# A change to a kernel

A Trainium2 kernel in raw Bass. Each change is traced through the code before it is run; then its result is given, and at the end why.

## The inputs

From the reference program:

~~~python
D_MODEL = 1024
BATCH = 1
SEQ = 512
DEPTH = 1
EPS = 1e-6
A_GROUPS = 8
A_GROUP_DIM = D_MODEL // A_GROUPS
A_WIDTH = A_GROUPS * A_GROUP_DIM
CHUNK = 128
B_HEADS = 8
B_HEAD_DIM = D_MODEL // 16
B_V_DIM = 2 * B_HEAD_DIM
QK_WIDTH = B_HEADS * 2 * B_HEAD_DIM
B_WIDTH = B_HEADS * B_V_DIM
Q_BLOCK = 128
IN_COLS = 2 * A_WIDTH + 2 * QK_WIDTH + B_WIDTH
N_GROUPS = 4
EXPERTS_PER_GROUP = 8
N_EXPERTS = N_GROUPS * EXPERTS_PER_GROUP
TOP_K = 2
D_EXPERT = D_MODEL // 4
MOE_BLOCK = 128
CHUNK_2 = 64
SB_BLOCK = 128
DN_HEADS = 4
DN_DK = 128
DN_DV = 128
DN_CONV = 4
SB_HEADS = 8
SB_DH = 64
DN_WIDTH = DN_HEADS * DN_DV
SB_WIDTH = SB_HEADS * SB_DH
N_BRANCH = 2
A_QKV1 = 2 * DN_HEADS * DN_DK + DN_WIDTH
A_Z1 = A_QKV1 + DN_WIDTH
A_B1 = A_Z1 + DN_HEADS
A_A1 = A_B1 + DN_HEADS
B_QKV1 = A_A1 + 3 * SB_WIDTH
B_Z1 = B_QKV1 + SB_WIDTH
G1 = B_Z1 + N_BRANCH * D_MODEL
PROJ_WIDTH = G1
_drawn_inputs = setup_inputs
def setup_inputs(seed=0):
    out = dict(first_inputs(seed))
    for name, value in second_inputs(seed + 1).items():
        if name != "x":
            out[name + "_2"] = value
    return out
def setup_inputs(seed=0):
    import zlib
    import numpy as np
    out = dict(_drawn_inputs(seed))
    spreads = {}
    factors = {'v_norm_g': 3.841,
     'b_s': 3.051,
     'q_norm_g': 4.395,
     'k_norm_g': 2.943,
     'lambda_k1': 5.281,
     'lambda_q2': 5.657,
     'sub_norm_g': 4.047,
     'b_gate': 3.865,
     'b_rg': 6.009,
     'b_re': 4.889,
     'norm_gain_2': 5.877,
     'b_gate_2': 8.0,
     'dn_out_gain_2': 8.0,
     'sb_q_gain_2': 8.0,
     'sb_k_gain_2': 8.0}
    for name, (base, spread) in spreads.items():
        noise = np.random.default_rng([zlib.crc32(name.encode()), seed]).standard_normal(out[name].shape)
        drawn = base * np.exp(spread * noise) if base else spread * noise
        out[name] = __import__('jax').numpy.asarray(drawn.astype(out[name].dtype))
    for name, factor in factors.items():
        out[name] = (out[name] * factor).astype(out[name].dtype)
    return out
~~~

## The kernel

This version passes the check below. Parts that the changes do not touch are left out, as marked.

~~~python
import collections
from contextlib import ExitStack
import concourse.bass as bass
import concourse.mybir as mybir
F32 = mybir.dt.float32
F32R = mybir.dt.float32r
I32 = mybir.dt.int32
U32 = mybir.dt.uint32
BF16 = mybir.dt.bfloat16
ALU = mybir.AluOpType
ACT = mybir.ActivationFunctionType
AX_X = mybir.AxisListType.X
MUL, ADD, SUB, MAX, MIN = ALU.mult, ALU.add, ALU.subtract, ALU.max, ALU.min
P = 128
BANKS = 8
BANK = 512
EPS = 1e-6
NEG = -1.0e30
class Signal:
    def __init__(self, sem, step=1):
        self.sem, self.step, self.count, self.at, self.counting = sem, step, 0, {}, True
    def mark(self, *event):
        self.count += self.step
        if event:
            assert self.counting or self.at[event] >= self.count, event
            if self.counting:
                self.at[event] = self.count
        return self.sem, self.step
    def also(self, *event):
        if self.counting:
            self.at[event] = self.count
# ... lines 32 to 39 left out
    def wait_ge(self, sem, value):
        if value > self.past.get(sem.name, 0):
            self.past[sem.name] = value
            self.e.wait_ge(sem, value)
# ... lines 44 to 53 left out
    def __exit__(self, *a):
        return False
class Banks:
    def __init__(self):
        self.of = {}
# ... lines 59 to 66 stand in the diff
def build(nc, x, norm1_g, w_in, v_norm_g, w_s, b_s, q_norm_g, k_norm_g, lambda_q1, lambda_k1,
          lambda_q2, lambda_k2, sub_norm_g, w_up_a, w_up_b, w_gate, b_gate, w_out, norm2_g, w_rg,
          b_rg, w_re, b_re, w1, w3, w2, norm_gain_2, w_in_2, b_gate_2, conv_w_2, a_log_2,
          dt_bias_2, dn_out_gain_2, sb_q_gain_2, sb_k_gain_2, w_up_a_2, w_up_b_2, w_out_2, out):
    ctx = ExitStack()
    sem = lambda name: ctx.enter_context(nc.semaphore(name))
    sb = lambda name, shape, dt=F32: ctx.enter_context(nc.sbuf_tensor(name, shape, dt))
    SEQ, D = x.shape[1], x.shape[2]
    NT = SEQ // P
    KD = D // P
    HB = 4
    UNIT = 2048
# ... lines 79 to 82 left out
    NG, NE = w_rg.shape[2], w_re.shape[2]
# ... lines 84 to 88 left out
    PAIRS = NE // 2
    COLS = PAIRS + EXTRA
    assert NE % (2 * NG) == 0 and 2 * CAP == P and COLS <= P
    DH, DK = a_log_2.shape[1], 128
# ... lines 93 to 104 left out
    with nc.sbuf_tensor("w_plain", [P, 2 * NS, UNIT], F32) as w_plain:
# ... lines 106 to 108 left out
    with nc.sbuf_tensor("h_plain", [P, 4, UNIT], F32) as h_plain:
        pass
    hthi = sb("hthi", [P, KD, SEQ], F32R)
    htlo = sb("htlo", [P, KD, SEQ], F32R)
    with nc.sbuf_tensor("y_plain", [P, 2, KD, SEQ], F32) as y_plain:
# ... lines 114 to 117 left out
    W = sb("work", [P, 4, UNIT])
    T = sb("scratch", [P, 5632])
# ... lines 120 to 125 left out
    mask = sb("mask", [P, 2, P], BF16)
    idx = sb("slot_tokens", [P, COLS], U32)
    PS = ctx.enter_context(nc.psum_tensor("PS", [P, BANKS, BANK], F32))
# ... lines 129 to 154 left out
    ident, ones, upper, vcols = const(P), const(P), const(P), const(P)
    level = [const(P) for _ in range(LEVELS)]
    same, causal = const(P), const(P)
    v_at, columns = [0], {}
# ... lines 159 to 161 left out
        columns[name] = vcols[:, at:at + n]
# ... lines 163 to 201 left out
    gq8 = {"q1": small(1), "q2": small(1)}
# ... lines 203 to 223 left out
    units, unit = [], {}
    def matrix(name, src, rows_, c0):
        unit[name] = len(units), rows_ // BANK
# ... lines 227 to 316 left out
    pe, ve, ac, po = (Signal(sem(f"{n}_done")) for n in ("tensor", "vector", "scalar", "pool"))
# ... lines 318 to 331 left out
    bank = Banks()
    def inside(*key):
        return PS[:, bank.of[key] if not pe.counting else 0, :]
    def emptied(key):
        done = ("out", *(key or ()))
        return ve[done] if done in ve.at else ac[done] if done in ac.at else (pe.sem, 0)
# ... lines 338 to 386 left out
    bat = T[0:NB, 3584:3584 + SEQ]
    ZA = m_all[:, 0:UNIT].rearrange("p (c n) -> p c n", c=HB)
    ZB = m_all[:, UNIT:2 * UNIT].rearrange("p (c n) -> p c n", c=HB)
    places = [T[:, n * BANK:(n + 1) * BANK] for n in range(11)]
    places += [W[:, 3, n * BANK:(n + 1) * BANK] for n in range(4)]
    places += [y_plain[:, a, n, :] for a in range(2) for n in range(KD)]
# ... lines 393 to 397 left out
    beside_sq = places[24].rearrange("p h n -> p (h n)")
    beside_nat = {"qb": raw[:, 1, :], "kb": raw[:, 2, :]}
    PAUSE = 5
    spread = lambda a, i: bc(by_tile(a, i), [P, DH, DK])
# ... lines 402 to 411 stand in the diff
    offs = {3: 0, 2: P, 1: 3 * P, 0: 6 * P}
    rounds = [((3, 2), 0, 3 * P), ((1,), 3 * P, 3 * P), ((0,), 6 * P, 4 * P)]
    sticks = [(pair, *r) for pair in range(SBH // 2) for r in rounds]
    STICKS, RING, STEEP = len(sticks), 3, 17.0
    SP_ = T[:, 0:4 * 10 * P].rearrange("p (b u n) -> p b u n", b=2, u=2)
    shares = [W[:, 3, 8 * P:14 * P], m_all[:, 0:6 * P], m_all[:, 6 * P:12 * P], W[:, 3, 0:8 * P]]
    shares = [a.rearrange("p (u n) -> p u n", u=2) for a in shares]
# ... lines 419 to 424 stand in the diff
    def tensor(e):
        on = Waits(e)
        def fresh(*key):
            bank.take(key)
            on.wait_ge(*emptied(bank.before[key]))
            return PS[:, bank.of[key], :]
        def turn(o, i):
            n = i.shape[0]
            return e.transpose(o, i, ident[0:n, 0:n])
        def passes(o, lh, ll, rh, rl, start, stop):
            e.matmul(o, lh, rh, start=start, stop=False)
            e.matmul(o, lh, rl, start=False, stop=False)
            return e.matmul(o, ll, rh, start=False, stop=stop)
        def normalise_by_tile(tag):
            on.wait_ge(*po["ident"])
            for k in range(KD):
                bank.take((tag, k))
            for i in range(NT):
                on.wait_ge(*(ve[tag, "xs", i] if i < NT - 1 else ac[tag, "xs", i]))
                for k in range(KD):
                    if i == 0:
                        on.wait_ge(*emptied(bank.before[tag, k]))
# ... lines 447 to 458 left out
        def router(i):
            of = slice(i * (NG + NE), (i + 1) * (NG + NE))
# ... lines 461 to 468 left out
        def halves(j):
            return (a.rearrange("p (k n) -> p k n", k=HB) for a in split_place(j))
        def part(name, b, kh, turned, hi, lo, ready=None, by_k=None):
            j0, n = unit[name, b]
            j, last = j0 + kh, kh == n - 1
            wh, wl = halves(j)
            for c in range(HB):
                cols, key = slice(c * P, c * P + P), (name, b, c)
# ... lines 477 to 479 left out
                for k in range(HB):
                    kk = kh * HB + k
                    on.wait_ge(*ve["lo", j])
                    if ready:
                        on.wait_ge(*ready)
                    if kh == 0 and k == 0:
                        on.wait_ge(*emptied(bank.before[key]))
                    if by_k:
                        on.wait_ge(*by_k(kk))
# ... lines 489 to 494 left out
                    if k == HB - 1 and last:
                        m.then_inc(*pe.mark(*key))
# ... lines 497 to 499 left out
                    elif k == HB - 1 and c == HB - 1:
                        m.then_inc(*pe.mark("unit", j))
                    yield
        def product(name, b, turned, hi, lo, ready=None, by_k=None, first=0):
# ... lines 504 to 506 left out
        def natural_in_steps(name, b, ready):
            j0, n = unit[name, b]
            parts = [tuple(halves(j0 + kh)) for kh in range(n)]
            kt = n * HB
            for c0 in range(0, HB, 2):
                for c in (c0, c0 + 1):
                    bank.take((name, b, c))
                for kh in range(n):
                    for c in (c0, c0 + 1):
                        cols, key = slice(c * P, c * P + P), (name, b, c)
                        wh, wl = parts[kh]
                        for k in range(HB):
                            kk = kh * HB + k
                            on.wait_ge(*ve["lo", j0 + kh])
                            on.wait_ge(*ready)
                            if kk == 0:
                                on.wait_ge(*emptied(bank.before[key]))
                            m = passes(PS[:, bank.of[key], :], hthi[:, kk, cols], htlo[:, kk, cols], wh[:, k, :],
                                       wl[:, k, :], kk == 0, kk == kt - 1)
                            if kk == kt - 1:
# ... lines 527 to 534 stand in the diff
        ps = fresh("vectors")
        e.transpose(ps[:, 0:P], vrows[:, :], ident).then_inc(*pe.mark("vectors"))
        bank.filled(("vectors",))
        normalise_by_tile("n1")
        h_ready = ve["out", "n1", KD - 1]
        for b in range(2):
            product("va", b, False, hthi, htlo, by_k=lambda k: ve["out", "n1", k])
            if b == 0:
                on.wait_ge(*po["spatial"])
                for half in range(2):
                    ps = fresh("wst", half)
                    for g in range(4):
                        m = turn(ps[:, g * P:g * P + P], wsn[:, half * 4 + g, :])
                    m.then_inc(*pe.mark("wst", half))
                    bank.filled(("wst", half))
                    ps = fresh("bsb", half)
                    on.wait_ge(*po["ones"])
# ... lines 552 to 556 left out
            for g in range(4):
                gg = b * 4 + g
                ps = fresh("z", gg)
                on.wait_ge(*ve["va", b, "normed"])
# ... lines 561 to 566 left out
        def turn_block(tag, b, src, ready):
            on.wait_ge(*ready)
            s = tiles(src)
            for c in range(HB):
                ps = fresh("turned", tag, b, c)
                for i in range(NT):
                    m = turn(ps[:, i * P:i * P + P], s[:, i, c * P:c * P + P])
                m.then_inc(*pe.mark("turned", tag, b, c))
                bank.filled(("turned", tag, b, c))
        def scores(b, n):
            h, i = steps[n]
            w = P * (i + 1)
            for c in range(2):
                ps = fresh("scores", b, n, c)
                on.wait_ge(*ac["out", "turned", "q", b, HB - 1])
                on.wait_ge(*ac["out", "turned", "k", b, HB - 1])
# ... lines 583 to 625 left out
        for half in range(2):
            product("q", half, False, hthi, htlo, h_ready, first=half)
            if half == 0:
# ... lines 629 to 631 left out
                e.matmul(ps[:, 0:1], ones[0:1, :], lam3[0:1, :], start=True, stop=True).then_inc(*pe.mark("nlam"))
# ... lines 633 to 660 left out
        ps = fresh("biases")
# ... lines 662 to 680 left out
        ps = fresh("rank")
# ... lines 682 to 684 left out
        e.matmul(rp, upper, both5, start=True, stop=False, skip_group_check=True)
# ... lines 686 to 690 left out
        ps = fresh("info")
# ... lines 692 to 696 left out
        ps = fresh("info weights")
# ... lines 698 to 733 left out
        def down(m):
            u, j = m % 2, unit["down", m][0]
            w = [raw_place(j + x).rearrange("p (k n) -> p k n", k=2) for x in range(2)]
            for half in range(2):
                ps = fresh("down", m, half)
                cols = slice(half * BANK, half * BANK + BANK)
# ... lines 740 to 766 left out
        with e.If(v):
# ... lines 768 to 771 left out
            for j in range(EXTRA):
# ... lines 773 to 786 left out
                for half in range(2):
                    cols = slice(half * BANK, half * BANK + BANK)
# ... lines 789 to 793 left out
        h_ready = ve["out", "n3", KD - 1]
# ... lines 795 to 809 left out
        ps = fresh("ba")
# ... lines 811 to 815 left out
        ps = fresh("dta")
# ... lines 817 to 821 left out
        ps = fresh("bat")
# ... lines 823 to 830 left out
        ps = fresh("sums")
# ... lines 832 to 861 left out
        def decays(i):
            on.wait_ge(*ve["GR", i])
            ps = fresh("decay", i)
            e.matmul(ps, ones, sets[i % 2][11].rearrange("p h n -> p (h n)"), start=True, stop=True).then_inc(
                *pe.mark("decay", i))
            bank.filled(("decay", i))
        def turn_weighted(i):
            on.wait_ge(*ve["kb", i])
            turn4(i, "kbT", heads(NAT[:, i, NH:2 * NH]))
        def delta_tile(i):
# ... lines 872 to 903 left out
            for c in range(2):
# ... lines 905 to 924 left out
                m.then_inc(*pe.mark(("qS", c), i))
# ... lines 926 to 937 left out
        def beside_steps():
            for name in ("qb", "kb"):
                yield from natural_in_steps(name, 0, h_ready)
# ... lines 941 to 946 left out
        for n, _ in enumerate(part("zb", 0, 1, True, hthi, htlo, h_ready)):
# ... lines 948 to 950 left out
        chains, beside = [chain(0), chain(1)], beside_steps()
        while chains:
            for c in list(chains):
                if next(c, "end") == "end":
                    chains.remove(c)
# ... lines 956 to 1008 stand in the diff
            on.wait_ge(*ac["out", "turned", "kb", 0, HB - 1])
            for j in blocks:
                o = offs[j] - at
                for u in range(2):
                    R = slice(64 * u, 64 * u + 64)
                    m = e.matmul(z[:, u, o:o + widths[j]], kS[R, pair, j * P:j * P + P], qS[R, pair, j * P:SEQ],
                                 start=len(blocks) == 1, stop=False, skip_group_check=True)
            on.wait_ge(*ve["tri"])
            for j in blocks:
                o = offs[j] - at
                for u in range(2):
                    m = e.matmul(z[:, u, o:o + P], mask[:, 0, :], mask[:, 1, :], start=False, stop=True, skip_group_check=True)
            m.then_inc(*pe.mark("stick", s))
        def stick_rest(s):
# ... lines 1023 to 1025 left out
            for j in blocks:
                o = offs[j] - at
                for j2 in range(j, NT):
                    for u in range(2):
                        m = e.matmul(z[:, u, o + (j2 - j) * P:o + widths[j]], tri if j2 == j else nones,
# ... lines 1031 to 1033 left out
        def stick_values(pair):
            b = out_bank(pair)
            on.wait_ge(*(emptied(before[b]) if pair < 2 else ve["out", "stick out", pair - 2]))
            on.wait_ge(*ac["out", "vb", 0, HB - 1])
            for s in (3 * pair + 2, 3 * pair + 1, 3 * pair):
                _, blocks, at, w = sticks[s]
                on.wait_ge(*ac["out", "stick", s])
                for j in reversed(blocks):
                    o = offs[j] - at
                    for u in range(2):
                        h, rows_ = 2 * pair + u, slice(SBD * u, SBD * u + SBD)
                        m = e.matmul(PS[rows_, b, j * P:SEQ], vS[:, j, h * SBD:(h + 1) * SBD],
# ... lines 1046 to 1053 stand in the diff
                stick_scores(s + 2)
            if s and s % 3 == 0:
# ... lines 1056 to 1064 stand in the diff
        for b in range(2):
            product("g2a", b, True, hthi, htlo, h_ready)
        for b in range(2):
            product("u2a", b, True, yhi[:, 0:4, :], ylo[:, 0:4, :], by_k=lambda k: ve["ya2", k])
        for b in range(2):
            product("g2b", b, True, hthi, htlo, h_ready)
        for b in range(2):
            product("u2b", b, True, yhi[:, 4:8, :], ylo[:, 4:8, :], by_k=lambda k: ve["yb2", k])
        for b in range(2):
            product("out", b, False, hthi, htlo, by_k=lambda k: ve["merged2", k])
    def vector(e):
        on = Waits(e)
        tt, ts, stt = e.tensor_tensor, e.tensor_scalar, e.scalar_tensor_tensor
        t_at[0] = TEMPORARIES
        next_unit = [0]
        def settle():
            on.wait_ge(*ve.now())
        def red(o, a, op, neg=False):
            return e.tensor_reduce(o, a, AX_X, op, negate=neg)
        def split():
            j = next_unit[0]
            next_unit[0] += 1
            hi, lo = split_place(j)
            on.wait_ge(*ac["hi", j])
            tt(lo, raw_place(j), as_f32(hi), SUB).then_inc(*ve.mark("lo", j))
        def mean_square(tag, n, count):
            ts(rms_tmp[:, 0:n], stat[tag][0], 1.0 / count, EPS, MUL, ADD).then_inc(*ve.mark("mean", tag))
# ... lines 1092 to 1104 left out
        def normalise(tag, gains, before=()):
# ... lines 1106 to 1110 left out
            for i in range(NT - 1):
                ts(xs[:, i, :], s[:, i, :], r[:, i:i + 1], None, MUL).then_inc(*ve.mark(tag, "xs", i))
# ... lines 1113 to 1115 left out
            for k in range(KD):
                on.wait_ge(*ac["hi", tag, k])
                stt(htlo[:, k, :], inside(tag, k), gains[:, k:k + 1], as_f32(hthi[:, k, :]), MUL,
                    SUB).then_inc(*ve.mark("out", tag, k))
        def group_norm(name, b, tag, dst, squares, width):
# ... lines 1121 to 1127 left out
            tt(d, d, bc(r, [P, n, width]), MUL).then_inc(*ve.mark(name, b, "normed"))
# ... lines 1129 to 1135 left out
        on.wait_ge(*ac["ba hi"])
        tt(wbal, wba, as_f32(wbah), SUB).then_inc(*ve.mark("ba split"))
        for b in range(2):
# ... lines 1139 to 1151 left out
            for g in range(4):
# ... lines 1153 to 1164 left out
                on.wait_ge(*ac["ya hi", gg])
                tt(ylo[:, gg, :], tmp, as_f32(yhi[:, gg, :]), SUB).then_inc(*ve.mark("ya", gg))
# ... lines 1167 to 1174 left out
        tt(lam3[0:1, :], lam2[0:1, 1:2], lam2[0:1, 0:1], SUB).then_inc(*ve.mark())
        settle()
        ts(lam3[0:1, :], lam3[0:1, :], -LAM_INIT, None, ADD).then_inc(*ve.mark("lam"))
# ... lines 1178 to 1303 left out
        def residual(b, c):
            cols = slice(b * BANK, b * BANK + BANK)
# ... lines 1306 to 1418 left out
        cur, step = 0, 1
        while step < NE:
# ... lines 1421 to 1423 left out
            cur, step = 1 - cur, 2 * step
# ... lines 1425 to 1459 left out
        for n in range(2):
            of = slice(n * NT, (n + 1) * NT)
# ... lines 1462 to 1517 left out
        with e.If(v):
# ... lines 1519 to 1521 left out
            for j in range(EXTRA):
# ... lines 1523 to 1533 left out
                for half in range(2):
                    cols = slice(half * BANK, half * BANK + BANK)
# ... lines 1536 to 1599 left out
        stt(gl, gl, -1.0, ea.unsqueeze(1).broadcast_to([P, NT, DH]), MUL, MUL).then_inc(*ve.mark("gl"))
        for n in range(2):
            part, tag = NAT[:, :, n * NH:(n + 1) * NH], f"len{n}"
            on.wait_ge(*ac["squares", tag])
            red(stat[tag][0], W[:, 3, :].rearrange("p (g d) -> p g d", d=DK), ADD).then_inc(*ve.mark("length", n))
            settle()
            r = inverse_rms(tag, N16, 1.0)
            if n == 0:
                settle()
                ts(r, r, DK ** -0.5, None, MUL).then_inc(*ve.mark())
            settle()
            for i in range(NT):
                v4 = heads(part[:, i, :])
                tt(v4, v4, bc(by_tile(r, i), [P, DH, DK]), MUL).then_inc(*ve.mark())
# ... lines 1614 to 1617 left out
        tt(edl, sums[:, N16:2 * N16], gc, SUB).then_inc(*ve.mark("edl"))
# ... lines 1619 to 1629 left out
        def weigh_turned(i):
# ... lines 1631 to 1633 left out
            tt(Kn, Kn, spread(betaf, i), MUL).then_inc(*ve.mark("kb", i))
            tt(Qn, Qn, spread(egc, i), MUL).then_inc(*ve.mark("qd", i))
        def differences(i):
            dec = sets[i % 2][5]
            on.wait_ge(*pe["decay", i])
            tt(dec, heads(inside("decay", i)), spread(gc, i), SUB).then_inc(*ve.mark("out", "decay", i))
            settle()
            ts(dec, dec, 0.0, None, MIN).then_inc(*ve.mark("dec", i))
        def delta_tile(i):
# ... lines 1643 to 1645 left out
            on.wait_ge(*pe["kk", i])
            on.wait_ge(*ac["decay", i])
            tt(MT, heads(inside("kk", i)), dec, MUL).then_inc(*ve.mark("out", "kk", i))
# ... lines 1649 to 1652 left out
            tt(TT, each(ident), BT, SUB).then_inc(*ve.mark("TT", i, 0))
# ... lines 1654 to 1660 left out
            for l in range(1, LEVELS):
# ... lines 1662 to 1671 left out
                if l < LEVELS - 1:
                    on.wait_ge(*pe[("TI", l), i])
                    settle()
                    tt(TI, TI, heads(inside(("TI", l), i)), SUB).then_inc(*ve.mark("out", ("TI", l), i))
                settle()
                tt(TT, TT, heads(inside(("TT", l), i)), SUB).then_inc(*ve.mark("TT", i, l))
# ... lines 1678 to 1682 left out
            for c in range(2):
                R = slice(64 * c, 64 * c + 64)
                on.wait_ge(*pe[("wS", c), i])
                if c:
                    on.wait_ge(*pe[("qS", 0), i])
                elif i:
                    on.wait_ge(*pe[("qS", 1), i - 1])
# ... lines 1690 to 1694 left out
                on.wait_ge(*pe[("qS", c), i])
# ... lines 1696 to 1700 left out
                ve.also("out", ("kv", c), i)
# ... lines 1702 to 1705 left out
        def chain(first):
            for i in range(first, NT, 2):
                for step in delta_tile(i):
                    while step == "state" and i and i - 1 not in finished:
                        yield
                    yield
                finished.add(i)
                ve.also("finished", i)
        def beside_steps():
# ... lines 1715 to 1721 stand in the diff
                    red(stat[name][0][:, c * SBH:(c + 1) * SBH], beside_sq.rearrange("p (g d) -> p g d", d=SBD),
# ... lines 1723 to 1729 stand in the diff
                d = beside_nat[name].rearrange("p (g d) -> p g d", d=SBD)
                on.wait_ge(*ac["out", name, 0, HB - 1])
# ... lines 1732 to 1738 stand in the diff
            weigh(i)
        for i in range(2):
            weigh_turned(i)
        split()
        for i in range(2):
            differences(i)
        silu_gate("zb", ZB)
        ve.also("tiles clear")
        chains, beside = [chain(0), chain(1)], beside_steps()
        while chains:
            for c in list(chains):
# ... lines 1750 to 1758 stand in the diff
        r = inverse_rms("dout", N16, DK)
        settle()
        for i in range(NT):
# ... lines 1762 to 1783 stand in the diff
            if pair > 1:
                on.wait_ge(*pe["rest", 3 * pair - 4])
            ts(SP_[:, pair % 2, :, at:at + w], stick_banks(s)[:, :, 0:w], STEEP, None, MIN).then_inc(
                *ve.mark("held", s))
        def stick_softplus(s):
            pair, blocks, at, w = sticks[s]
            sp = SP_[:, pair % 2, :, at:at + w]
            on.wait_ge(*ac["log part", s])
            tt(sp, stick_banks(s)[:, :, 0:w], sp, MAX).then_inc(*ve.mark("keep", s))
        def stick_out(pair):
            on.wait_ge(*pe["stick values", pair])
            if pair:
                on.wait_ge(*ac["yb2 hi", pair - 1])
                settle()
            tt(OUT_, PS[:, out_bank(pair), :], ZB[:, pair, :], MUL).then_inc(*ve.mark("out", "stick out", pair))
        def stick_low(pair):
            on.wait_ge(*ac["yb2 hi", pair])
            tt(ylo[:, 4 + pair, :], OUT_, as_f32(yhi[:, 4 + pair, :]), SUB).then_inc(*ve.mark("yb2", pair))
        def stick_clear(pair):
# ... lines 1803 to 1821 stand in the diff
            if s > 3 and s % 3 == 1:
                stick_out(s // 3 - 1)
        stick_out(SBH // 2 - 1)
        stick_low(SBH // 2 - 1)
        ve.also("stick end")
# ... lines 1827 to 1841 left out
        for b in range(2):
# ... lines 1843 to 1845 left out
            for c in range(HB):
                cols = slice(b * BANK, b * BANK + BANK)
                on.wait_ge(*pe["out", b, c])
                on.wait_ge(*x2_got["all"])
                tt(xw[:, c, cols], inside("out", b, c), xw[:, c, cols], ADD).then_inc(*ve.mark("result", b, c))
                ve.also("out", "out", b, c)
    def scalar(e):
        on = Waits(e)
        next_unit, table = [0], [None]
        def settle():
            on.wait_ge(*ac.now())
# ... lines 1857 to 1868 left out
        def split():
            j = next_unit[0]
            next_unit[0] += 1
            hi, _ = split_place(j)
            on.wait_ge(*raw_got[raw_slot[j]][j])
            if split_prior[j] is not None:
                on.wait_ge(*pe["unit", split_prior[j]])
            act(hi, raw_place(j), ACT.Copy).then_inc(*ac.mark("hi", j))
# ... lines 1877 to 1882 left out
        def normalise(tag, gains, ready, before=()):
            s = tiles(m_all[:, :])
            use(LOGS)
            for i in range(NT):
                on.wait_ge(*ready(i))
# ... lines 1888 to 1896 left out
            for k in range(KD):
                on.wait_ge(*pe[tag, k])
                act(hthi[:, k, :], inside(tag, k), ACT.Copy, scale=gains[:, k:k + 1]).then_inc(*ac.mark("hi", tag, k))
        def natural_block(name, b, dst, squares, free=()):
            for c in range(HB):
                o = tiles(dst)[:, c, :]
                on.wait_ge(*pe[name, b, c])
                for f in free:
                    on.wait_ge(*f)
                act(o, inside(name, b, c), ACT.Copy).then_inc(*ac.mark("out", name, b, c))
                if squares is not None:
                    settle()
                    act(tiles(squares)[:, c, :], o, ACT.Square).then_inc(*ac.mark())
            ac.also("squares", name, b)
# ... lines 1911 to 1917 left out
        act(wbah, wba, ACT.Copy).then_inc(*ac.mark("ba hi"))
        for b in range(2):
# ... lines 1920 to 1931 left out
            for g in range(4):
                gg = b * 4 + g
                on.wait_ge(*ve["gated", gg])
                act(yhi[:, gg, :], spat_tmp[:, g % 2, :], ACT.Copy).then_inc(*ac.mark("ya hi", gg))
# ... lines 1936 to 1948 left out
        def turn_block(tag, b, dst, gain, free):
            d = dst.rearrange("p (c n) -> p c n", c=HB)
            for c in range(HB):
                on.wait_ge(*pe["turned", tag, b, c])
                for f in free:
                    on.wait_ge(*f)
                act(d[:, c, :], inside("turned", tag, b, c), ACT.Copy, scale=gain).then_inc(
                    *ac.mark("out", "turned", tag, b, c))
# ... lines 1957 to 2192 left out
        act(beta, ba[:, :, 0:DH], ACT.Sigmoid).then_inc(*ac.mark("beta"))
# ... lines 2194 to 2200 left out
        act(ea, dta[:, DH:], ACT.Exp).then_inc(*ac.mark("softplus"))
# ... lines 2202 to 2233 left out
        def delta_tile(i):
# ... lines 2235 to 2252 left out
            for c in range(2):
# ... lines 2254 to 2260 left out
                on.wait_ge(*pe[("qS", c), i])
                act(Vn[R], heads(inside(("qS", c), i))[R], ACT.Copy).then_inc(*ac.mark("out", ("qS", c), i))
                yield
        finished = set()
        def chain(first):
            for i in range(first, NT, 2):
                for step in delta_tile(i):
                    while step == "state" and i and i - 1 not in finished:
                        yield
                    yield
                finished.add(i)
        def beside_steps():
            before = None
            for name in ("qb", "kb"):
# ... lines 2275 to 2281 stand in the diff
                    if before:
                        on.wait_ge(*ve[before])
                    else:
                        on.wait_ge(*ve["lo", LATE - 2])
                        on.wait_ge(*ve["tiles clear"])
                    before = "sums", name, c
# ... lines 2288 to 2298 stand in the diff
            turn_keys(i)
        split()
        for i in range(2):
            weighted(i)
        free = lambda c: ve["out", "za", 0, HB - 2 + c]
# ... lines 2304 to 2307 left out
        chains, beside = [chain(0), chain(1)], beside_steps()
        while chains:
            for c in list(chains):
                if next(c, "end") == "end":
                    chains.remove(c)
                next(beside, None)
        for _ in beside:
            pass
# ... lines 2316 to 2329 stand in the diff
            on.wait_ge(*ve["held", s])
            act(sp, sp, ACT.Exp).then_inc(*ac.mark())
            settle()
            act(sp, sp, ACT.Ln, bias=1.0).then_inc(*ac.mark("log part", s))
        def stick_shares(s):
            pair, blocks, at, w = sticks[s]
            on.wait_ge(*pe["rest", s])
            if s // 3 >= (2 if s % 3 == 0 else 1):
                on.wait_ge(*pe["stick values", s // 3 - (2 if s % 3 == 0 else 1)])
            act(shares_of(s)[:, :, 0:w], stick_banks(s)[:, :, 0:w], ACT.Exp).then_inc(*ac.mark("out", "stick", s))
        def stick_high(pair):
# ... lines 2341 to 2346 stand in the diff
            if s > 3 and s % 3 == 1:
# ... lines 2348 to 2354 stand in the diff
        for b in range(2):
            split()
        gates("g2b", bg2, KD, [ve["first merged"]])
        for k in range(KD):
            ac.also("merged2", "gate", k)
# ... lines 2360 to 2362 left out
    def gpsimd(e):
        on = Waits(e)
        def settle():
            on.wait_ge(*po.now())
        e.memset(ident, 0.0).then_inc(*po.mark())
        settle()
        e.affine_select(out=ident, in_=ident, compare_op=ALU.not_equal, fill=1.0, base=0, pattern=[[-1, P]],
                        channel_multiplier=1).then_inc(*po.mark("ident"))
        settle()
        e.memset(ones, 1.0).then_inc(*po.mark("ones"))
        settle()
        e.affine_select(out=upper, in_=ones, compare_op=ALU.is_gt, fill=0.0, base=0, pattern=[[1, P]],
                        channel_multiplier=-1).then_inc(*po.mark("upper"))
# ... lines 2376 to 2418 left out
        with e.If(v):
# ... lines 2420 to 2423 left out
            for j in range(EXTRA):
                if j:
                    more.wait_ge(*ov_y[j - 1])
                of = idx[:, PAIRS + j:PAIRS + j + 1]
# ... lines 2428 to 2439 left out
    def sync(e):
        on = Waits(e)
        def load(j):
# ... lines 2443 to 2456 left out
            elif MOE <= prior < TWO:
                on.wait_ge(*pe["unit", prior])
            elif prior < LATE <= j and s:
                on.wait_ge(*pe["turned", "kb" if s == 2 else "qb", 0, HB - 1])
            else:
                on.wait_ge(*ve["lo", prior])
# ... lines 2463 to 2525 left out
        for b in range(2):
            for c in range(HB):
                cols = slice(b * BANK, b * BANK + BANK)
# ... lines 2529 to 2559 left out
def kernel(**inputs):
# ... lines 2561 to 2565 left out
    for name in INPUTS:
        a = np.ascontiguousarray(inputs[name])
        arrays[f"in_{name}"] = a
        args.append(nc.dram_tensor(f"in_{name}", a.shape, mybir.dt.from_np(a.dtype),
                                   kind="ExternalInput").ap())
    shape = inputs["x"].shape
    args.append(nc.dram_tensor("result", shape, F32, kind="ExternalOutput").ap())
# ... lines 2573 to 2575 left out
~~~

## The check

Each version is built for the chip and then run in the instruction-level simulator with its race detector on. The run must end, and the outputs must be finite and agree with the reference within bounds. A version can fail by a data race, a semaphore race, a deadlock, NaN or inf, wrong values, a read of memory that it has not written, or a refusal by the build. The simulator fills memory that was never written with NaN and refuses most reads of bytes that still belong to an earlier tile. The race detector takes semaphore waits and drains, with what follows from them, as order. Queue order serves between TensorE's matmuls and transposes, except in the row-tile case below; on another engine it does not order a compute instruction's write after an earlier compute instruction's read, whatever the distance. It also counts as data races, when nothing orders them, two engines on one PSUM bank and 32-partition quadrant, reads included; two matmuls from different row tiles of one tiling mode into one bank and quadrant; and two Pool instructions in which different Q7 cores both read or both write the same 16 partitions, the cores being counted from each operand's start partition. A wait on an engine's compute instruction covers its earlier compute instructions. Most reads of SBUF or PSUM bytes last written under another tensor's name are refused, padding included.

## Change 1, to the kernel above

~~~diff
--- before.py
+++ after.py
@@ -59,8 +59,11 @@
         self.begin()
     def begin(self):
         self.full, self.inside, self.before = collections.deque(range(BANKS)), [None] * BANKS, {}
-    def take(self, key):
-        b = self.full.popleft()
+    def take(self, key, b=None):
+        if b is None:
+            b = self.full.popleft()
+        else:
+            self.full.remove(b)
         self.before[key], self.inside[b], self.of[key] = self.inside[b], key, b
     def filled(self, key):
         self.full.append(self.of[key])
@@ -402,10 +405,9 @@
     each = lambda a: a.unsqueeze(1).broadcast_to([P, DH, P])
     O = NAT[:, :, 2 * NH:3 * NH]
     sq_out = T[:, 0:UNIT]
-    tmp2 = T[:, UNIT:UNIT + 2 * BANK].rearrange("p (u n) -> p u n", u=2)
+    tmp2 = T[:, 2 * UNIT:2 * UNIT + 2 * BANK].rearrange("p (u n) -> p u n", u=2)
     SQ2 = T[:, 0:UNIT]
-    qS = W[:, 1, :].rearrange("p (c n) -> p c n", c=HB)
-    kS = W[:, 2, :].rearrange("p (c n) -> p c n", c=HB)
+    qS, kS = y_plain[:, 0, HB:, :], y_plain[:, 1, HB:, :]
     vS = tiles(W[:, 0, :])
     tri, nones = level[0], level[1]
     widths = [SEQ - P * j for j in range(NT)]
@@ -419,6 +421,7 @@
     shares_of = lambda s: shares[s // 3 % 2 if s % 3 == 0 else 1 + s % 3]
     OUT_ = T[:, 40 * P:40 * P + BANK]
     stick_banks = lambda s: PS[:, 2 * (s % RING):2 * (s % RING) + 2, :]
+    ring_banks = lambda s: (2 * (s % RING), 2 * (s % RING) + 1)
     out_bank = lambda pair: 2 * RING + pair % 2
     before = dict.fromkeys(range(BANKS))
     TEMPORARIES = t_at[0]
@@ -527,8 +530,9 @@
                                 m.then_inc(*pe.mark(*key))
                                 bank.filled(key)
                                 if c == HB - 1:
-                                    for unit_ in range(n):
-                                        pe.also("unit", j0 + unit_)
+                                    pe.also("unit", j0 + kh)
+                            elif c == HB - 1 and k == HB - 1:
+                                m.then_inc(*pe.mark("unit", j0 + kh))
                             yield
         on.wait_ge(*vec_got["all"])
         on.wait_ge(*po["ident"])
@@ -956,53 +960,42 @@
                 next(beside, None)
         for _ in beside:
             pass
-        def delta_output():
+        def turn_output(h):
             on.wait_ge(*ve["O"])
-            for h in range(DH):
-                ps = fresh("ya2", h)
-                for i in range(NT):
-                    m = turn(ps[:, i * P:i * P + P], O[:, i, h * DK:h * DK + DK])
-                m.then_inc(*pe.mark("ya2", h))
-                bank.filled(("ya2", h))
-        def product_around(name, b, hi, lo, ready, early):
-            j0, n = unit[name, b]
-            for c in range(HB):
-                bank.take((name, b, c))
-            for kh in range(2):
-                j = j0 + kh
-                wh, wl = halves(j)
-                for c in range(HB):
-                    key = name, b, c
-                    on.wait_ge(*ve["lo", j])
-                    on.wait_ge(*ready)
-                    if kh == 0:
-                        on.wait_ge(*emptied(bank.before[key]))
-                    for k in range(HB):
-                        kk, cols = kh * HB + k, slice(c * P, c * P + P)
-                        m = passes(PS[:, bank.of[key], :], hi[:, kk, cols], lo[:, kk, cols], wh[:, k, :],
-                                   wl[:, k, :], kk == 0, kk == KD - 1)
-                    if kh:
-                        m.then_inc(*pe.mark(*key))
-                        bank.filled(key)
-                    elif c == HB - 1:
-                        m.then_inc(*pe.mark("unit", j))
-                if kh == 0:
-                    early()
-            pe.also("unit", j)
-        product_around("vb", 0, hthi, htlo, h_ready, delta_output)
-        for name in ("qb", "kb"):
-            turn_block(name, 0, beside_nat[name], ve[name, 0, "normed"])
-        for n in range(BANKS):
-            bank.take(("claimed", n))
-            before[bank.of["claimed", n]] = bank.before["claimed", n]
+            ps = fresh("ya2", h)
+            for i in range(NT):
+                m = turn(ps[:, i * P:i * P + P], O[:, i, h * DK:h * DK + DK])
+            m.then_inc(*pe.mark("ya2", h))
+            bank.filled(("ya2", h))
+        def value_columns(kh, c):
+            j, key = unit["vb", 0][0] + kh, ("vb", 0, c)
+            wh, wl = halves(j)
+            on.wait_ge(*ve["lo", j])
+            if kh == 0:
+                on.wait_ge(*emptied(bank.before[key]))
+            for k in range(HB):
+                kk, cols = kh * HB + k, slice(c * P, c * P + P)
+                m = passes(PS[:, bank.of[key], :], hthi[:, kk, cols], htlo[:, kk, cols], wh[:, k, :], wl[:, k, :],
+                           kk == 0, kk == KD - 1)
+            if kh:
+                m.then_inc(*pe.mark(*key))
+                bank.filled(key)
+                if c == HB - 1:
+                    pe.also("unit", j)
+            elif c == HB - 1:
+                m.then_inc(*pe.mark("unit", j))
+        def claim(first, last):
+            for n in range(first, last):
+                bank.take(("claimed", n), n)
+                before[n] = bank.before["claimed", n]
         def stick_scores(s):
             pair, blocks, at, w = sticks[s]
             z = stick_banks(s)
             if len(blocks) > 1:
                 on.wait_ge(*ve["cleared", pair])
             elif s < RING:
-                for u in range(2):
-                    on.wait_ge(*emptied(before[2 * s + u]))
+                for b in ring_banks(s):
+                    on.wait_ge(*emptied(before[b]))
             else:
                 on.wait_ge(*ac["out", "stick", s - RING])
             on.wait_ge(*ac["out", "turned", "qb", 0, HB - 1])
@@ -1046,8 +1039,27 @@
                                      shares_of(s)[:, u, o:o + widths[j]], start=j == 0, stop=j == NT - 1,
                                      skip_group_check=True)
             m.then_inc(*pe.mark("stick values", pair))
+        turn_block("qb", 0, beside_nat["qb"], ve["qb", 0, "normed"])
+        for c in range(HB):
+            bank.take(("vb", 0, c), BANKS - HB + c)
+        value_columns(0, 0)
+        value_columns(0, 1)
+        value_columns(0, 2)
+        turn_block("kb", 0, beside_nat["kb"], ve["kb", 0, "normed"])
+        value_columns(0, 3)
+        claim(0, 2)
         stick_scores(0)
+        value_columns(1, 0)
+        turn_output(0)
+        turn_output(1)
+        value_columns(1, 1)
+        turn_output(2)
+        turn_output(3)
+        value_columns(1, 2)
+        claim(2, 4)
         stick_scores(1)
+        value_columns(1, 3)
+        claim(4, BANKS)
         for s in range(STICKS):
             stick_rest(s)
             if s + 2 < STICKS:
@@ -1056,9 +1068,9 @@
                 stick_values(s // 3 - 1)
         stick_values(SBH // 2 - 1)
         for s in range(STICKS - RING, STICKS):
-            for u in range(2):
-                bank.inside[2 * (s % RING) + u] = "stick", s
-                bank.full.append(2 * (s % RING) + u)
+            for b in ring_banks(s):
+                bank.inside[b] = "stick", s
+                bank.full.append(b)
         for pair in (SBH // 2 - 2, SBH // 2 - 1):
             bank.inside[out_bank(pair)] = "stick out", pair
             bank.full.append(out_bank(pair))
@@ -1715,7 +1727,7 @@
             for name in ("qb", "kb"):
                 for c in range(HB):
                     for step in range(HB if c % 2 else 3 * HB):
-                        if name == "qb" and c == 0 and step == HB:
+                        if name == "qb" and c == 0 and step == HB or c == 2 and step == 2 * HB + 1:
                             split()
                         yield
                     on.wait_ge(*ac["squares", name, c])
@@ -1723,7 +1735,6 @@
                         ADD).then_inc(*ve.mark("sums", name, c))
                 settle()
                 mean_square(name, 32, SBD)
-                split()
                 yield
                 r = inverse_root(name, 32)
                 settle()
@@ -1732,7 +1743,8 @@
                 tt(d, d, bc(r, [P, 32, SBD]), MUL).then_inc(*ve.mark(name, 0, "normed"))
                 for _ in range(PAUSE - 1):
                     yield
-                split()
+                if name == "qb":
+                    split()
                 for _ in range(PAUSE):
                     yield
         for i in range(2):
@@ -1750,9 +1762,17 @@
                 if next(c, "end") == "end":
                     chains.remove(c)
                 next(beside, None)
+        ve.also("chains")
         for _ in beside:
             pass
-        ve.also("chains")
+        split()
+        on.wait_ge(*pe["turned", "qb", 0, 0])
+        settle()
+        tt(tri, upper, ones, SUB).then_inc(*ve.mark())
+        settle()
+        ts(mask[:, 1, :], tri, -NEG, None, MUL).then_inc(*ve.mark())
+        e.tensor_copy(mask[:, 0, :], ident).then_inc(*ve.mark())
+        ts(nones, ones, -1.0, None, MUL).then_inc(*ve.mark("tri"))
         on.wait_ge(*ac["o squares"])
         red(stat["dout"][0], sq_out.rearrange("p (g d) -> p g d", d=DK), ADD).then_inc(*ve.mark())
         settle()
@@ -1762,22 +1782,14 @@
             v4 = heads(O[:, i, :])
             tt(v4, v4, bc(by_tile(r, i), [P, DH, DK]), MUL).then_inc(*ve.mark())
         ve.also("O")
-        for h in range(DH):
+        def output(h):
             on.wait_ge(*pe["ya2", h])
             if h > 1:
                 on.wait_ge(*ve["ya2", h - 2])
             stt(tmp2[:, h % 2, :], inside("ya2", h), dng, ZA[:, h, :], MUL, MUL).then_inc(*ve.mark("out", "ya2", h))
+        def output_low(h):
             on.wait_ge(*ac["ya2 hi", h])
             tt(ylo[:, h, :], tmp2[:, h % 2, :], as_f32(yhi[:, h, :]), SUB).then_inc(*ve.mark("ya2", h))
-        ve.also("delta out")
-        split()
-        on.wait_ge(*pe["turned", "kb", 0, HB - 1])
-        settle()
-        tt(tri, upper, ones, SUB).then_inc(*ve.mark())
-        settle()
-        ts(mask[:, 1, :], tri, -NEG, None, MUL).then_inc(*ve.mark())
-        e.tensor_copy(mask[:, 0, :], ident).then_inc(*ve.mark())
-        ts(nones, ones, -1.0, None, MUL).then_inc(*ve.mark("tri"))
         def stick_held(s):
             pair, blocks, at, w = sticks[s]
             on.wait_ge(*pe["stick", s])
@@ -1803,19 +1815,30 @@
             if pair:
                 on.wait_ge(*ac["out", "stick", 3 * pair - 3])
             else:
-                for u in range(2):
-                    on.wait_ge(*emptied(before[u]))
+                for b in ring_banks(0):
+                    on.wait_ge(*emptied(before[b]))
             e.memset(stick_banks(0)[:, :, 0:3 * P], 0.0).then_inc(*ve.mark("cleared", pair))
         stick_clear(0)
         stick_held(0)
+        output(0)
+        output(1)
+        output_low(0)
+        stick_softplus(0)
+        output_low(1)
+        output(2)
+        output(3)
+        output_low(2)
+        output_low(3)
+        ve.also("delta out")
         stick_held(1)
         for s in range(STICKS):
-            stick_softplus(s)
+            if s:
+                stick_softplus(s)
             if s > 4 and s % 3 == 2:
                 stick_low(s // 3 - 1)
             if 0 < s < STICKS - 1:
                 stick_held(s + 1)
-            if s == 1:
+            if s in (5, 8):
                 split()
             if s % 3 == 1 and s // 3 + 1 < SBH // 2:
                 stick_clear(s // 3 + 1)
@@ -2275,7 +2298,7 @@
                 dst = tiles(beside_nat[name])
                 for c in range(HB):
                     for step in range((HB if c % 2 else 3 * HB) - 1):
-                        if name == "qb" and c == 0 and step == HB:
+                        if name == "qb" and c == 0 and step == HB or c == 2 and step == 2 * HB:
                             split()
                         yield
                     on.wait_ge(*pe[name, 0, c])
@@ -2288,11 +2311,11 @@
                     act(beside_sq, inside(name, 0, c), ACT.Square).then_inc(*ac.mark("squares", name, c))
                     act(dst[:, c, :], inside(name, 0, c), ACT.Copy).then_inc(*ac.mark("out", name, 0, c))
                     yield
-                split()
                 root(name, 32)
                 for _ in range(PAUSE):
                     yield
-                split()
+                if name == "qb":
+                    split()
                 for _ in range(PAUSE):
                     yield
         for i in range(2):
@@ -2316,14 +2339,13 @@
         settle()
         on.wait_ge(*ve["chains"])
         act(tiles(sq_out), O, ACT.Square).then_inc(*ac.mark("o squares"))
+        turn_block("qb", 0, qS.rearrange("p c n -> p (c n)"), gq8["q2"], [ve["chains"]])
+        split()
         root("dout", N16)
-        for h in range(DH):
+        turn_block("kb", 0, kS.rearrange("p c n -> p (c n)"), columns["k2"], [ve["chains"]])
+        def output_high(h):
             on.wait_ge(*ve["out", "ya2", h])
             act(yhi[:, h, :], tmp2[:, h % 2, :], ACT.Copy).then_inc(*ac.mark("ya2 hi", h))
-        natural_block("vb", 0, W[:, 0, :], None, [pe["ya2", DH - 1]])
-        turn_block("qb", 0, W[:, 1, :], gq8["q2"], [pe["ya2", DH - 1]])
-        split()
-        turn_block("kb", 0, W[:, 2, :], columns["k2"], [pe["ya2", DH - 1]])
         def stick_log(s):
             pair, blocks, at, w = sticks[s]
             sp = SP_[:, pair % 2, :, at:at + w]
@@ -2341,6 +2363,9 @@
             on.wait_ge(*ve["out", "stick out", pair])
             act(yhi[:, 4 + pair, :], OUT_, ACT.Copy).then_inc(*ac.mark("yb2 hi", pair))
         stick_log(0)
+        for h in range(DH):
+            output_high(h)
+        natural_block("vb", 0, W[:, 0, :], None, [pe["ya2", DH - 1]])
         stick_log(1)
         for s in range(STICKS):
             stick_shares(s)
@@ -2348,7 +2373,7 @@
                 stick_high(s // 3 - 1)
             if s + 2 < STICKS:
                 stick_log(s + 2)
-            if s == 0:
+            if s in (4, 7):
                 split()
         stick_high(SBH // 2 - 1)
         gates("g2a", bg2, 0, [pe["stick values", SBH // 2 - 1]])
~~~

### Trace

1. The diff, in order.
- `Banks.take` gains an optional bank `b`, removed from `full` instead of popped.
- `tmp2` moves from T columns 2048–3071 to 4096–5119. `qS`/`kS` move from W rows 1 and 2 to `y_plain[:, 0, 4:, :]` and `y_plain[:, 1, 4:, :]`.
- `ring_banks` is new: ring slot s gives banks 2(s%3) and 2(s%3)+1.
- `natural_in_steps` marks `("unit", j0+kh)` per half instead of both at the end.
- Tensor tail: `delta_output` and `product_around` become `turn_output(h)`, `value_columns(kh, c)` and `claim`. vb is pinned to banks 4–7, and the kb turns, scores 0 and 1 and the ya2 turns are interleaved with it.
- Vector: splits move, `chains` is marked earlier, the `tri`/`mask`/`nones` writes move up, and `output`/`output_low` run after `stick_held(0)`.
- Scalar: splits move, the qb/kb turned copies run early, and `output_high` then `natural_block("vb", ...)` follow `stick_log(0)`.

2. `take(key, b)`. Does `full.remove(b)` ever miss? The old tail popped all eight banks in its claim loop, after every earlier group had been filled. In the new code `turn_block("qb")` pops and refills four, so all eight are free when `bank.take(("vb", 0, c), BANKS - HB + c)` removes 4, 5, 6 and 7. The kb turns cycle the remaining four, then `claim(0, 2)` removes 0 and 1. These removals succeed.

3. `tmp2` in T. T has 5632 columns. `tmp2` ends at 5120, where `OUT_` begins. `SP_` covers 0–5119 as two halves of 2560, so `tmp2` lies in half b=1, used first by pair 1 (s=3). `stick_held(0)` writes half 0 only. `sq_out` is columns 0–2047, reduced by Vector with a `settle` behind it before `stick_held(0)`. No overlap while `tmp2` is live before s=3.

4. `qS`/`kS`. They are written and read under the name `y_plain`, so the name rule is met. The chains' places also use `y_plain`, and both scalar copies wait on `ve["chains"]`. `yhi[:, 4 + pair, :]` overwrites qS of a pair only in `stick_high(pair)`, which follows `stick values` of that pair through `stick_out`. Closed.

5. Unit marks and splits. For c0=2 the new `elif` fires at kh=0, c=3, k=3 (kk=3, not kt-1=7), so unit j0 is marked once and the last half by `also`. Vector's old splits from the chains on: 1 + 2 + 2 + 1 + 1 = 7. New: qb 3, kb 1, one after, then s=5 and s=8, also 7. Scalar's: 3 + 1 + 1 + 2 = 7. Scalar's step 8 lies inside range(11) and Vector's step 9 inside range(12). Counts agree. The `split_prior` table is left out.

6. Tensor tail, deque by hand. After the four vb takes `full` holds 0–3 in some order. The kb turns pop and append each once, so the order returns. `claim(0, 2)` leaves [a, b], where a and b are 2 and 3 in some order.
- `stick_scores(0)` takes no bank from the deque.
- `value_columns(1, 0)` runs `m.then_inc(*pe.mark(*key))` and `bank.filled(key)`: `full` = [a, b, 4].
- `turn_output(0)` pops a and appends it: [b, 4, a].
- `turn_output(1)` pops b: [4, a, b].
- `value_columns(1, 1)` appends 5: [4, a, b, 5].
- `turn_output(2)` calls `fresh("ya2", 2)`, which pops 4.

7. What does that `fresh` wait on? `self.before[key]` becomes `self.inside[4]`, which is `("vb", 0, 0)`. `emptied` looks up `("out", "vb", 0, 0)`. No printed Vector line marks it; Scalar marks it in `natural_block`: `act(o, inside(name, b, c), ACT.Copy).then_inc(*ac.mark("out", name, b, c))`. So Tensor, before the ya2 transposes of h=2, waits for Scalar to have copied vb column 0 out of bank 4. For a and b the wait was on the turned kb copies, which Scalar performs early, so h=0 and h=1 pass.

8. Can Scalar reach that copy? Its order is `stick_log(0)`, then `output_high(0..3)`, then `natural_block("vb", 0, W[:, 0, :], None, [pe["ya2", DH - 1]])`. `output_high(2)` waits on `ve["out", "ya2", 2]`. Vector's `output(2)` first does `on.wait_ge(*pe["ya2", 2])`, the mark made by the very `turn_output(2)` that is blocked. Inside `natural_block`, each column also waits on `pe["ya2", 3]`, still later on Tensor's queue. Both paths return to Tensor.

9. Could an earlier value of the semaphore satisfy the wait? `Signal` holds one running count per engine and `at[event]` is the count at that event. The copy of vb column 0 is counted after all four `output_high` increments, so Scalar's semaphore cannot get there without them. Could `Waits` drop the wait as already past? `past` rises only to values already waited for on that engine's queue. Tensor's earlier waits on Scalar, such as the turned kb outputs, are smaller counts. The wait is issued and is not met.

10. Could Tensor issue `turn_output(2)` by another route? The Trainium skill's PSUM page states that MATMULs start and complete in program order, and here the sequencer's wait precedes the transposes. h=2 has no other producer. The old code had only the four vb banks held and unfilled during `delta_output`, so the ya2 turns cycled the other four, and the free condition `pe["ya2", DH - 1]` was harmless there.

11. Remaining places, briefly. `tri`, `mask` and `nones` are written after `pe["turned", "qb", 0, 0]` and a `settle()`, which covers Vector's own earlier reads of the levels. `stick_clear(0)` waits for banks 0 and 1 to be emptied of kb turns. The bank wait for score slot 1 uses `before[2]` and `before[3]`, which after the deadlock point is never reached.

12. Weighing. The cycle is Tensor `fresh("ya2", 2)` → Scalar `out vb 0 0` → Scalar `output_high(2)` → Vector `output(2)` → Tensor `ya2 2`. It rests on printed lines, holds whichever order banks 2 and 3 have, and holds on every schedule. No race or illegal operand was found ahead of it. The forecast is that the run stops in a deadlock at the third ya2 turn.

Verdict before the run: it deadlocks (chance of passing: 3 in 100).

### Result

The version deadlocked.

~~~text
DeadlockException: Deadlock detected!
simulate(): machine quiescent with 42 timeline(s) still parked — deadlock:
  core 0 I-10984: parked on SemWait { wait: SyncWait { sync_type: semaphore, id: 101, ant_name: Some("vector_done"), wait_mode: sem_ge_imm, wait_value: Some(953), wait_reg: None }, receive_overhead_ns: 8 }
  core 0 I-11511: parked on SemWait { wait: SyncWait { sync_type: semaphore, id: 96, ant_name: Some("barrier_Pool_Activation_PE_DVE_SP_gather"), wait_mode: sem_ge_imm, wait_value: Some(4), wait_reg: None }, receive_overhead_ns: 8 }
  core 0 I-622: parked on SemWait { wait: SyncWait { sync_type: semaphore, id: 101, ant_name: Some("vector_done"), wait_mode: sem_ge_imm, wait_value: Some(972), wait_reg: None }, receive_overhead_ns: 0 }
  core 0 I-6289: parked on SemWait { wait: SyncWait { sync_type: semaphore, id: 102, ant_name: Some("scalar_done"), wait_mode: sem_ge_imm, wait_value: Some(597), wait_reg: None }, receive_overhead_ns: 29 }
[cut]
~~~

## Trying a fix

Steps 6 to 8 found it: `turn_output(2)` pops bank 4 and waits for Scalar's vb copy. The parked `scalar_done` 597 and `vector_done` 953 fit that cycle; the message is cut, so which line owns each is unproved. The ya2 turns must stay in banks 2 and 3.

~~~diff
--- before.py
+++ after.py
@@ -428,6 +428,6 @@
     def tensor(e):
         on = Waits(e)
-        def fresh(*key):
-            bank.take(key)
+        def fresh(*key, b=None):
+            bank.take(key, b)
             on.wait_ge(*emptied(bank.before[key]))
             return PS[:, bank.of[key], :]
@@ -963,5 +963,5 @@
         def turn_output(h):
             on.wait_ge(*ve["O"])
-            ps = fresh("ya2", h)
+            ps = fresh("ya2", h, b=2 + h % 2)
             for i in range(NT):
                 m = turn(ps[:, i * P:i * P + P], O[:, i, h * DK:h * DK + DK])
~~~

`turn_output(2)` and `turn_output(3)` now wait for Vector's `output(0)` and `output(1)`, which need only earlier turns. Banks 2 and 3 are in `full` at each take and again at `claim(2, 4)`; `stick_scores(1)` then waits for `output(2)` and `output(3)`, both ahead of `stick_held(1)`. No count changes. The remaining risk is a second fault behind the deadlock, in the left-out split priors and places or the moved buffers. The printed lines show none, so a pass is likely. Chance of passing: 83 in 100.

The patched version passed the check.

The pass confirms that keeping the ya2 turns off the vb banks removes the deadlock; the patched version was not run on a chip. It cures the fault and keeps the interleaving. It gives up the free choice of bank: turns 2 and 3 must reuse banks 2 and 3 and wait for `output(0)` and `output(1)`. Another place to mend is `bank.filled(key)` in `value_columns`, held back until `claim(4, BANKS)`.

## Why change 1 failed

The deciding rule comes from the code: `fresh` waits for the reader of the bank's previous holder, and `bank.filled(key)` puts a bank back in the list as soon as Tensor's last write to it is in its program, whether or not that reader can run yet. Before the change all four vb banks stayed out of `full` during the ya2 turns, so none could be drawn. The waits are real semaphore waits, and the Trainium skill's page on hangs lists an unsatisfiable set of them as a cause, so a chip would likely hang too (not run).

The trace in hindsight. The forecast was right, and by the real cause: steps 6 to 8 decided it. Recounting the deque, the seven splits on each engine and the `tmp2` columns 4096 to 5119 agrees with the code.

Step 4 relied on `yhi` lying over `y_plain`, whose definition is left out, and step 5 left `split_prior` open. The deadlock settled neither, but the patched version keeps both and passes the check. The trace named no second fault, and none showed once the deadlock was gone.

To carry over. When products and short-lived tiles are interleaved over a rotating bank list, run the list by hand and, for each take, follow the previous holder's reader to see whether it waits, directly or through other engines, on the instruction taking the bank or on a later one of the same queue.
